# A change to a kernel

A Trainium2 kernel in raw Bass. Each change is traced through the code before it is run; then its result is given, and at the end why.

## The inputs

From the reference program:

~~~python
D_MODEL = 1024
BATCH = 1
SEQ = 512
DEPTH = 2
DEC_BATCH = 8
DEC_SEQ = 8
PAST_LEN = 2048
PAGE_SIZE = 128
N_META = 16
MLA_HEADS = 8
MLA_Q_RANK = 256
MLA_KV_RANK = 128
MLA_NOPE = 64
MLA_ROPE = 32
MLA_V = 64
MLA_SCALE = (MLA_NOPE + MLA_ROPE) ** -0.5
ROPE_THETA = 10000.0
Q_BLOCK = 128
GLA_HEADS = 4
GLA_DK = 32
GLA_DV = 64
GLA_GATE_RANK = 16
GLA_TAU = 16.0
ML_HEADS = 4
ML_DH = 64
ML_WIDTH = ML_HEADS * ML_DH
CONV_W = 4
CHUNK = 64
MIX_WIDTH = MLA_HEADS * MLA_V + GLA_HEADS * GLA_DV + ML_WIDTH
N_EXPERTS = 16
N_GROUPS = 4
E_PER_GROUP = N_EXPERTS // N_GROUPS
TOP_K = 2
D_EXPERT = 256
ALPHA = (2 * DEPTH) ** 0.25
BETA = (8 * DEPTH) ** -0.25
LN_EPS = 1e-5
RMS_EPS = 1e-6
IN_SIZES = (MLA_Q_RANK, MLA_KV_RANK, MLA_ROPE,
            GLA_HEADS * GLA_DK, GLA_HEADS * GLA_DK, GLA_HEADS * GLA_DV, GLA_GATE_RANK, GLA_HEADS * GLA_DV,
            ML_WIDTH, ML_WIDTH, ML_HEADS, ML_HEADS, ML_WIDTH)
D_IN = sum(IN_SIZES)
~~~

The reference program's inputs, by name, type and shape:

~~~text
x_prompt: float32 [1, 512, 1024]
x_sample: float32 [8, 8, 1024]
cache_kv_latent: float32 [2, 160, 128, 128]
cache_k_rope: float32 [2, 160, 128, 32]
state_gla: float32 [2, 8, 4, 32, 64]
state_mlstm_C: float32 [2, 8, 4, 64, 64]
state_mlstm_n: float32 [2, 8, 4, 64]
state_mlstm_m: float32 [2, 8, 4]
state_mlstm_conv: float32 [2, 8, 3, 256]
page_table: int32 [8, 16]
meta_tokens: float32 [16, 1024]
ln_in_g: float32 [1024]
ln_in_b: float32 [1024]
w_in: float32 [2, 1024, 1976]
mla_q_norm: float32 [2, 256]
mla_w_uq: float32 [2, 256, 768]
mla_kv_norm: float32 [2, 128]
mla_w_ukv: float32 [2, 128, 1024]
gla_w_a: float32 [2, 16, 128]
gla_b_a: float32 [2, 128]
gla_norm: float32 [2, 64]
ml_conv_w: float32 [2, 4, 256]
ml_conv_b: float32 [2, 256]
ml_w_q: float32 [2, 4, 64, 64]
ml_w_k: float32 [2, 4, 64, 64]
ml_b_i: float32 [2, 4]
ml_b_f: float32 [2, 4]
ml_norm: float32 [2, 256]
ml_skip: float32 [2, 256]
w_out: float32 [2, 1024, 1024]
ln1_g: float32 [2, 1024]
ln1_b: float32 [2, 1024]
ln2_g: float32 [2, 1024]
ln2_b: float32 [2, 1024]
router_w: float32 [1024, 16]
router_bias: float32 [16]
moe_w_gate: float32 [2, 16, 1024, 256]
moe_w_up: float32 [2, 16, 1024, 256]
moe_w_down: float32 [2, 16, 256, 1024]
~~~

## The kernel

This version passes the check below. Parts that the changes do not touch are left out, as marked.

~~~python
from contextlib import ExitStack
import numpy as np
import concourse.bass as bass
from concourse import mybir
F32 = mybir.dt.float32
I32 = mybir.dt.int32
ALU = mybir.AluOpType
ACT = mybir.ActivationFunctionType
AX = mybir.AxisListType
P = 128
D = 1024
KD = D // P
DEPTH = 2
N_META, SEQ = 16, 512
TP = N_META + SEQ
NSEQ, TS = 8, 8
T = TP + NSEQ * TS
HALF = T // 2
# ... lines 19 to 27 left out
SCALE = float((NOPE + ROPE) ** -0.5)
# ... lines 29 to 32 left out
CONV = 4
C = 66
NCH = TP // C
# ... lines 36 to 38 left out
ALPHA = float((2 * DEPTH) ** 0.25)
LN_EPS, RMS_EPS = 1e-5, 1e-6
NEG = -1.0e30
QT = 16
NQ = TP // QT
NOVER = 2 * T // P
# ... lines 45 to 52 stand in the diff
       ("ml_skip", 2), ("ln1_g", 8), ("ln1_b", 8), ("ln2_g", 8), ("ln2_b", 8)]
VROW, _n = {}, 0
for _k, _w in VEC:
    VROW[_k] = _n
    _n += DEPTH * _w
# ... lines 58 to 60 left out
VW = dict(VEC)
def shape_constants():
# ... lines 63 to 65 left out
    def put(name, a):
        nonlocal n
        a = np.asarray(a, f).reshape(a.shape[0], -1)
        full = np.zeros((P, a.shape[1]), f)
        full[:a.shape[0]] = a
        at[name] = (n, a.shape[1])
        n += a.shape[1]
        out.append(full)
# ... lines 74 to 97 left out
    put("epsln", np.full((P, 1), LN_EPS))
    put("epsrms", np.full((P, 1), RMS_EPS))
# ... lines 100 to 102 left out
    put("rowrem", np.stack([p % ROWS_PAGE + l * POOL * ROWS_PAGE for l in range(DEPTH)], 1))
# ... lines 104 to 114 left out
def build(nc, I, O, at, ncols):
    with ExitStack() as ctx:
# ... lines 117 to 119 left out
        def S(name):
            if name not in sems:
                sems[name] = ctx.enter_context(nc.semaphore(name))
            return sems[name]
# ... lines 124 to 130 left out
        bif = sb("bif", [4, 2 * DEPTH])
        routerw = sb("routerw", [P, KD, E])
        rbias = sb("rbias", [P, E])
        xT = sb("xT", [P, KD, T])
        zT = sb("zT", [P, KD, T])
        mix = sb("mix", [P, KD, T])
        wslot = sb("wslot", [P, NSLOT, KD, P])
        lnr = sb("lnr", [P, T])
        OVN = 28900
        over = sb("over", [P, OVN])
        ps = ctx.enter_context(nc.psum_tensor("ps", [P, 8, 512], F32))
        def col(name, l, k=0):
            r = VROW[name] + (l * VW[name] if name in VW else 0) + k
            return vec[:, r:r + 1]
# ... lines 145 to 147 left out
            def get(self, *dims):
                w = int(np.prod(dims))
                v = over[:, self.n:self.n + w]
                self.n += w
                assert self.n <= OVN, self.n
                if len(dims) == 2:
                    v = v.rearrange("p (a b) -> p a b", b=dims[1])
                elif len(dims) == 3:
                    v = v.rearrange("p (a b c) -> p a b c", b=dims[1], c=dims[2])
                elif len(dims) == 4:
                    v = v.rearrange("p (a b c d) -> p a b c d", b=dims[1], c=dims[2], d=dims[3])
                return v
# ... lines 160 to 167 left out
        cq = base.get(2, T)
        ckv = base.get(T)
        small = base.get(T)
        rec = Area(base.n)
        og = rec.get(2, T)
        gq, gk = og[:, 0, :], og[:, 1, :]
        gv, gr, mv, mo = (rec.get(2, T) for _ in range(4))
        mup = rec.get(2, TP + CONV - 1)
        mus = rec.get(2, NSEQ, TS + CONV - 1)
# ... lines 177 to 179 left out
        mqm = rec.get(2, 2, T)
# ... lines 181 to 185 left out
        tmp1, tmp2, gb = nd[:, 0, 0, :], nd[:, 0, 1, :], nd[:, 1, 0, :]
# ... lines 187 to 203 left out
        ig, fg, rowF, rowm, rowwp, rowe = (mix[0:4, i, :] for i in range(6))
# ... lines 205 to 228 left out
        NPB = 5
        pq = att2.get(NPB, TP)
# ... lines 231 to 242 left out
        assert 2 * KEYS_ROW * LAT <= TP * H and 2 * KEYS_ROW * ROPE <= 2 * T
        psm = att4.get(PAST + 16)
        psT = mix[:, 0:4, :].rearrange("p a b -> p (a b)")[:, 0:17 * P]
# ... lines 246 to 269 left out
        dyn = sb("dyn", [P, NOVER + 1], I32)
        bnst = sb("bnst", [P, TT, 2, 6])
        bnag = sb("bnag", [P, TT, 2])
        rstd = sb("rstd", [P, TT])
# ... lines 274 to 279 stand in the diff
            return sum(1 for c in plan[:g + 1] if c == plan[g])
        rel_sem = {"A": S("released_by_scalar"), "D": S("released_by_vector")}
        filled = S("bank_filled")
        def full(eng, key):
            eng.wait_ge(filled, index[key] + 1)
        def bank(key):
            return ps[:, index[key] % 8, :]
        def rel(ins, key, who):
            assert plan[index[key]] == who, key
            ins.then_inc(rel_sem[who], 1)
# ... lines 290 to 297 left out
        def wseq(l, what, j):
            return l * (len(CHUNKS) + KD) + (j if what == "in" else len(CHUNKS) + j)
        block_ = ctx.enter_context(nc.Block())
        @block_.tensor
        def _(pe):
# ... lines 303 to 312 left out
            def group(key, consumer):
                g = len(plan)
                plan.append(consumer)
                index[key] = g
                if g >= 8:
                    released(g - 8)
                return ps[:, g % 8, :]
            def drained(key):
                released(index[key])
            def done(ins):
                ins.then_inc(filled, 1)
            def tr(out, in_, n):
                return nc.tensor.transpose(out, in_, ident[0:n, 0:n])
            def layer_norm(n):
                for h in range(2):
                    b = group(("mean", n, h), "D")
                    for k in range(KD):
                        i = mm(b[:, 0:HALF], ones, zT[:, k, SH[h]], start=(k == 0), stop=(k == KD - 1))
                    done(i)
                for h in range(2):
                    wait("ln_squared", 2 * n + h + 1)
                    b = group(("var", n, h), "A")
                    for k in range(KD):
                        i = mm(b[:, 0:HALF], ones, xT[:, k, SH[h]], start=(k == 0), stop=(k == KD - 1))
# ... lines 337 to 339 left out
            b = group("vec", "A")
            done(tr(b[:, 0:P], vecrows[:, :], P))
            def to_features(n):
                wait("rows_normed", n + 1)
                for k in range(KD):
                    for x in range(2):
                        b = group(("xin", n, k, x), "DA"[k % 2])
# ... lines 347 to 351 left out
            for l in range(DEPTH):
                barrier(pe, "pe")
                wait("wsmall_loaded", 16 * 5 * (l + 1))
                wait("rec_zeroed", l + 1)
                for h in range(2):
                    b = group(("small", l, h), "A")
# ... lines 358 to 377 stand in the diff
                    for j in range(2):
                        for h in range(2):
                            b = group(("mqk", l, qk, j, h), "A")
                            done(mm(b[:, 0:HALF], wqk[:, qk, j, :], uc[:, j, SH[h]], start=True, stop=True))
                wait("rows_done", l + 1)
                for n, row in enumerate((rowwp, rowe)):
                    for j in range(2):
# ... lines 385 to 392 stand in the diff
                for c in range(NCH + 1):
                    smp = c == NCH
                    n = NS if smp else C
                    cs = slice(c * C, c * C + n)
                    w = 4 * n
                    b = group(("gtok", l, c), "A")
                    for q, src in enumerate((gv[:, 0, cs], gv[:, 1, cs], kt[:, cs])):
                        i = tr(b[0:n, q * P:(q + 1) * P], src, P)
                    done(i)
                    b = group(("vtok", l, c), "A")
                    for q in range(2):
                        i = tr(b[0:n, q * P:(q + 1) * P], mv[:, q, cs], P)
# ... lines 405 to 407 left out
                    b = group(("logw", l, c), "A")
# ... lines 409 to 412 left out
                    for j in range(2):
                        i = mm(b[0:n, 2 * j * n:2 * (j + 1) * n], mk[:, j, cs], mqm[:, j, :, cs], start=True, stop=True)
                    done(i)
                    b = group(("ktok", l, c), "D")
# ... lines 417 to 422 stand in the diff
                        wait("gla_state", (NCH + 1) * l + c)
                    b = group(("go", l, c), "A")
                    for hd in range(GH):
                        r = slice(64 * (hd % 2), 64 * (hd % 2) + 64)
                        o = b[r, (hd // 2) * n:(hd // 2) * n + n]
                        mm(o, gtok[0:n, hd * GV:(hd + 1) * GV], am[0:n, hd * n:(hd + 1) * n], start=True, stop=False)
                        if smp:
                            for s in range(NSEQ):
                                i = mm(o[:, s * TS:(s + 1) * TS], sgs[:, s, :], qm[:, hd, TP + s * TS:TP + (s + 1) * TS],
# ... lines 432 to 441 left out
                            if hd < GH - 1:
                                i.then_inc(S("gla_vm_read"), 1)
                    else:
                        for hd in range(GH):
# ... lines 446 to 451 stand in the diff
                        wait("ml_state", (NCH + 1) * l + c)
                    b = group(("nd", l, c), "A")
                    for hd in range(MH):
                        r = slice(64 * (hd % 2), 64 * (hd % 2) + 64)
                        j = hd // 2
                        for x in range(2):
                            o = b[r, (2 * x + j) * n:(2 * x + j + 1) * n]
                            mm(o, vaug[0:n, hd, x * DH:(x + 1) * DH], qkw[0:n, hd * n:(hd + 1) * n], start=True, stop=False)
                            if smp:
                                for s in range(NSEQ):
                                    i = mm(o[:, s * TS:(s + 1) * TS], cns[:, j, s, x * DH:(x + 1) * DH],
                                           mqw[:, j, hd % 2, TP + s * TS:TP + (s + 1) * TS], start=False, stop=(s == NSEQ - 1))
# ... lines 464 to 466 left out
                    drained(("ktok", l, c))
# ... lines 468 to 482 left out
                    else:
                        b = group(("mu", l, c), "D")
# ... lines 485 to 488 left out
                for j in range(2):
                    for h in range(2):
                        wait("gla_sq", l + 1)
                        b = group(("gn", l, j, h), "A")
                        done(mm(b[:, 0:HALF], block, qm[:, j, SH[h]], start=True, stop=True))
                wait("ml_h", l + 1)
                for j in range(2):
                    for h in range(2):
                        b = group(("mm_", l, j, h), "D")
                        done(mm(b[:, 0:HALF], block, nd[:, 0, j, SH[h]], start=True, stop=True))
# ... lines 499 to 524 left out
                for hd in range(H):
                    r = slice(64 * (hd % 2), 64 * (hd % 2) + 64)
                    if hd == 0:
                        drained(("q", l, 5, 1))
                        drained(("wukT", l, 3))
# ... lines 530 to 539 left out
                drained(("qlat", l, H - 1, 0))
                drained(("qlat", l, H - 1, 1))
                drained(("ctok", l, 8))
                barrier(pe, "pe")
                for step in range(NQ + 3):
# ... lines 545 to 575 left out
                    if step >= 3:
# ... lines 577 to 579 left out
                        drained(("pt", l, i_, (nb - 1) // 4))
# ... lines 581 to 601 left out
                def scores_of(p_):
                    cols = [slice(TP + (2 * p_ + s) * TS, TP + (2 * p_ + s + 1) * TS) for s in range(2)]
                    for s in range(2):
                        drained(("kT", l, p_, s, 3))
                        drained(("kT", l, p_, s, 2))
                        drained(("krT", l, p_, s))
# ... lines 608 to 633 left out
                def latents_of(p_):
                    drained(("psT", l, p_, 4))
                    drained(("psT", l, p_, 3))
# ... lines 637 to 653 left out
                drained(("so", l, NSEQ // 2 - 1))
# ... lines 655 to 661 left out
                drained(("omla", l, 3, 0))
                drained(("omla", l, 3, 1))
                barrier(pe, "pe")
                for m in range(KD):
                    u = wseq(l, "out", m)
                    wait(f"wslot{u % NSLOT}", 16 * (u // NSLOT + 1))
# ... lines 668 to 673 left out
                drained(("out", l, KD - 1, 1))
# ... lines 675 to 706 left out
                def up(e):
                    wait(f"wgu{e % 2}", 32 * ((l * E + e) // 2 + 1))
                    for x in range(2):
                        drained(("xg", l, e, x))
# ... lines 711 to 720 left out
                def down(e):
                    wait(f"wdn{e % 2}", 16 * ((l * E + e) // 2 + 1))
                    drained(("hT", l, e))
# ... lines 724 to 768 left out
        def prompt_pT(eng, l, i_, op, who):
# ... lines 770 to 773 left out
            for x in range(2):
# ... lines 775 to 778 left out
                full(eng, key)
# ... lines 780 to 787 left out
                rel(i, key, who)
        @block_.scalar
        def _(act):
            f_ = nc.scalar.activation
            def sig(ins, name, k=1):
                ins.then_inc(S(name), k)
            def inverse_root(key, out, scale, eps):
                full(act, key)
                rel(f_(out, bank(key)[:, 0:HALF], ACT.Ln, bias=eps, scale=scale), key, "A")
                act.drain()
                return f_(out, out, ACT.Exp, scale=-0.5)
            def copy(key, dst, src, scale=None):
                full(act, key)
                if scale is None:
                    rel(f_(dst, src, ACT.Copy), key, "A")
                else:
                    rel(f_(dst, src, ACT.Copy, scale=scale), key, "A")
            def layer_norm(n):
                for h in range(2):
                    act.wait_ge(S("ln_centred"), 2 * n + h + 1)
                    sig(f_(xT[:, :, SH[h]], zT[:, :, SH[h]], ACT.Square), "ln_squared")
                for h in range(2):
                    sig(inverse_root(("var", n, h), lnr[:, SH[h]], 1.0 / D, cst("epsln")), "ln_root")
            copy("vec", vec[:, :], bank("vec")[:, 0:P])
            act.drain().then_inc(S("vec_ready"), 1)
            def root_of_rows(n):
                act.wait_ge(S("rows_var"), n + 1)
                f_(rstd, bnag[:, :, 1], ACT.Ln, bias=cst("epsln"))
                act.drain()
                sig(f_(rstd, rstd, ACT.Exp, scale=-0.5), "rows_root")
            def to_features(n, g, b, l):
                for k in range(1, KD, 2):
                    for x in range(2):
                        key = ("xin", n, k, x)
                        full(act, key)
                        q = slice(0, 512) if x == 0 else slice(512, T)
                        rel(f_(xT[:, k, q], bank(key)[:, 0:q.stop - q.start], ACT.Identity, bias=col(b, l, k), scale=col(g, l, k)), key, "A")
            root_of_rows(0)
            to_features(0, "ln_in_g", "ln_in_b", 0)
            for l in range(DEPTH):
                barrier(act, "act")
# ... lines 829 to 849 stand in the diff
                sig(f_(rowe, rowe, ACT.Ln, bias=cst("one", 4)), "fgate_ln")
                act.wait_ge(S("ga_abs"), l + 1)
# ... lines 852 to 865 stand in the diff
                            key = ("mqk", l, qk, j, h)
                            b = bank(key)
                            if qk:
                                copy(key, mk[:, j, SH[h]], b[:, 0:HALF], DH ** -0.5)
                            else:
                                full(act, key)
                                f_(mqm[0:64, j, 0, SH[h]], b[0:64, 0:HALF], ACT.Copy)
                                rel(f_(mqm[64:128, j, 1, SH[h]], b[64:128, 0:HALF], ACT.Copy), key, "A")
                for n, dst in enumerate((wpb, enmb)):
                    for j in range(2):
                        for h in range(2):
                            copy(("spread", l, n, j, h), dst[:, j, SH[h]], bank(("spread", l, n, j, h))[:, 0:HALF])
                act.drain().then_inc(S("spread_ready"), 1)
                for c in range(NCH + 1):
                    smp = c == NCH
                    n = NS if smp else C
                    cs = slice(c * C, c * C + n)
                    copy(("gtok", l, c), gtok[0:n, :], bank(("gtok", l, c))[0:n, 0:3 * P])
                    copy(("vtok", l, c), vaug[0:n, :, 0:DH], bank(("vtok", l, c))[0:n, 0:256].rearrange("p (h v) -> p h v", h=MH))
                    key = ("logw", l, c)
                    full(act, key)
                    if c:
                        act.wait_ge(S("kws_done"), (NCH + 1) * l + c)
# ... lines 889 to 900 stand in the diff
                        i = inverse_root(("gn", l, j, h), gv[:, j, SH[h]], 1.0 / GV, cst("epsrms"))
                i.then_inc(S("gla_root"), 1)
                act.wait_ge(S("ml_centred"), l + 1)
                f_(nd[:, 1, :, :], nd[:, 0, :, :], ACT.Square).then_inc(S("ml_hsq"), 1)
# ... lines 905 to 909 left out
                for j in range(4):
                    copy(("wukT", l, j), wukT[:, j, :], bank(("wukT", l, j))[:, 0:P])
                f_(qn[:, 0:2, :], cq, ACT.Square)
                f_(sq, ckv, ACT.Square)
# ... lines 914 to 919 left out
                for m in range(6):
                    if m == 4:
                        act.wait_ge(S("ckv_done"), l + 1)
                    for h in range(2):
                        dst = qn[:, m, SH[h]] if m < 4 else qra[:, m - 4, SH[h]]
                        copy(("q", l, m, h), dst, bank(("q", l, m, h))[:, 0:HALF])
                act.drain().then_inc(S("qra_ready"), 1)
                for hd in range(H):
                    copy(("qlat", l, hd, 1), qlat[:, SH[1], hd], bank(("qlat", l, hd, 1))[:, 0:HALF])
                for t in range(9):
                    n = P if t < 4 else QT
                    copy(("ctok", l, t), ctok[0:n, t, :], bank(("ctok", l, t))[0:n, 0:LAT + ROPE])
                act.drain().then_inc(S("ctok_ready"), 1)
                barrier(act, "act")
                for step in range(NQ + 2):
                    if step < NQ:
# ... lines 936 to 941 left out
                        for x, (a, z) in enumerate(((0, min(W, 512)), (512, W))):
# ... lines 943 to 945 left out
                            full(act, key)
                            i = f_(pq[:, i_ % NPB, a:z], bank(key)[:, 0:z - a], ACT.Exp, bias=nmq[:, i_ % NPB:i_ % NPB + 1],
                                   scale=SCALE, accum_out=smq[:, i_ % NPB, x:x + 1])
                            rel(i, key, "A")
# ... lines 950 to 1022 left out
                def overflow(k, count):
                    with act.If(count > k):
# ... lines 1025 to 1028 left out
                        f_(eh[:, 0, :], ps[:, 2, 0:F], ACT.Exp, scale=-1.0).then_inc(S(f"over_exp_{l}"), 1)
                        act.wait_ge(S(f"over_down_{l}"), k + 1)
                        f_(yt[:, 0, :], ps[:, 4:6, :].rearrange("p b n -> p (b n)"), ACT.Copy).then_inc(S(f"over_y_{l}"), 1)
# ... lines 1032 to 1043 left out
        def _(dve):
            v = nc.vector
            tt, ts_, stt = v.tensor_tensor, v.tensor_scalar, v.scalar_tensor_tensor
            def sig(name):
                dve.drain().then_inc(S(name), 1)
            def copy(key, dst, src):
                full(dve, key)
                rel(v.tensor_copy(dst, src), key, "D")
            def layer_norm(n, g, b, l):
                for h in range(2):
                    key = ("mean", n, h)
                    full(dve, key)
                    z = zT[:, :, SH[h]]
                    i = stt(z, bank(key)[:, 0:HALF].unsqueeze(1).to_broadcast([P, KD, HALF]), -1.0 / D, z, ALU.mult, ALU.add)
                    rel(i, key, "D")
                    sig("ln_centred")
                for h in range(2):
                    dve.wait_ge(S("ln_root"), 2 * n + h + 1)
                    tt(xT[:, :, SH[h]], zT[:, :, SH[h]], lnr[:, SH[h]].unsqueeze(1).to_broadcast([P, KD, HALF]), ALU.mult)
                dve.drain()
                for k in range(KD):
                    ts_(xT[:, k, :], xT[:, k, :], col(g, l, k), col(b, l, k), ALU.mult, ALU.add)
                sig("ln_done")
            def one_over_one_plus(x):
                ts_(x, x, 1.0, None, ALU.add)
                dve.drain()
                v.reciprocal(x, x)
                dve.drain()
            def norm_rows(n):
# ... lines 1073 to 1082 left out
                for t in range(TT):
                    q = rows_of(t)
                    ts_(tok(t, q), tok(t, q), bnag[0:q, t, 0:1], rstd[0:q, t:t + 1], ALU.subtract, ALU.mult)
                sig("rows_normed")
            def to_features(n, g, b, l):
                for k in range(0, KD, 2):
                    for x in range(2):
                        key = ("xin", n, k, x)
                        full(dve, key)
                        q = slice(0, 512) if x == 0 else slice(512, T)
                        rel(ts_(xT[:, k, q], bank(key)[:, 0:q.stop - q.start], col(g, l, k), col(b, l, k), ALU.mult, ALU.add), key, "D")
            v.memset(bnag, 1.0)
            dve.wait_ge(S("const_loaded"), 16)
            v.tensor_copy(tokid, cst("token"))
            sig("token_ids")
            dve.wait_ge(S("x_loaded"), 16 * 5)
            norm_rows(0)
            dve.wait_ge(S("vec_ready"), 1)
# ... lines 1101 to 1113 stand in the diff
                    for k in range(CONV):
                        for o, src in zip(outs, (mup[:, c, k:k + TP], mus[:, c, :, k:k + TS])):
                            w = col("conv_w", l, 2 * k + c)
                            if k == 0:
                                ts_(o, src, w, col("conv_b", l, c), ALU.mult, ALU.add)
                            else:
# ... lines 1120 to 1138 stand in the diff
                v.tensor_tensor_scan(rowF, cst("reset", 4), fg, 0.0, ALU.mult, ALU.add)
                v.tensor_tensor_scan(rowm[:, 0:TP], fg[:, 0:TP], ig[:, 0:TP], 0.0, ALU.add, ALU.max)
                for s in range(NSEQ):
                    q = slice(TP + s * TS, TP + (s + 1) * TS)
                    v.tensor_tensor_scan(rowm[:, q], fg[:, q], ig[:, q], msS[0:4, s:s + 1], ALU.add, ALU.max)
# ... lines 1144 to 1146 left out
                tt(rowt, ig, rowF, ALU.subtract)
                v.tensor_copy(ms0[0:4, 1:NCH], rowm[:, C - 1:TP - C:C])
                dve.drain()
                tt(rowwp[:, 0:TP].rearrange("p (c t) -> p c t", c=NCH), ms0[0:4, :].unsqueeze(2).to_broadcast([4, NCH, C]),
                   rowM[:, 0:TP].rearrange("p (c t) -> p c t", c=NCH), ALU.subtract)
                tt(rowwp[:, TP:T].rearrange("p (c t) -> p c t", c=NSEQ), msS[0:4, :].unsqueeze(2).to_broadcast([4, NSEQ, TS]),
                   rowM[:, TP:T].rearrange("p (c t) -> p c t", c=NSEQ), ALU.subtract)
# ... lines 1154 to 1170 stand in the diff
                    r = slice(GK * hd, GK * hd + GK)
# ... lines 1172 to 1177 stand in the diff
                dve.wait_ge(S("spread_ready"), l + 1)
                for j in range(2):
                    tt(mqw[:, j, :, :], mqm[:, j, :, :], wpb[:, j, :].unsqueeze(1).to_broadcast([P, 2, T]), ALU.mult)
                sig("mqw_done")
                for c in range(NCH + 1):
                    smp = c == NCH
# ... lines 1184 to 1187 left out
                    full(dve, key)
                    rel(tt(am[0:n, 0:w], bank(key)[0:n, 0:w], cst("tri_s" if smp else "tri", n), ALU.mult), key, "D")
                    dve.wait_ge(S("w_ready"), (NCH + 1) * l + c + 1)
                    key = ("qk", l, c)
                    full(dve, key)
                    rel(tt(qkw[0:n, 0:w], bank(key)[0:n, 0:w], wd_[0:n, 0:w], ALU.mult), key, "D")
# ... lines 1194 to 1196 left out
                        wlast_ = ws[0:n, :].unsqueeze(2)
                    else:
                        wlast_ = wd_[0:n, 0:w].rearrange("p (h t) -> p h t", h=4)[:, :, n - 1:n]
                    key = ("ktok", l, c)
                    full(dve, key)
# ... lines 1202 to 1208 stand in the diff
                            if hd >= 2:
                                dve.wait_ge(S("gla_vm_read"), (GH - 1) * l + hd - 1)
                            tt(vm[0:n, hd % 2, :].rearrange("p (s v) -> p s v", s=NSEQ),
                               gtok[0:n, hd * GV:(hd + 1) * GV].unsqueeze(1).to_broadcast([n, NSEQ, GV]), seqm, ALU.mult)
                            sig("gla_vmask")
                        key = ("gs", l, c)
                        full(dve, key)
                        rel(tt(sgs, sgs, bank(key).rearrange("p (s v) -> p s v", s=NSEQ), ALU.add), key, "D")
                        dve.drain()
                        tt(sgs, sgs, geb[:, TP + TS - 1:T:TS].unsqueeze(2).to_broadcast([P, NSEQ, GV]), ALU.mult)
                        sig("gla_state")
                        drained_by_other(dve, ("vtok", l, c))
                        for hd in range(MH):
                            if hd == 2:
                                dve.wait_ge(S("ml_vm_read"), 2 * l + 1)
                            if hd == 3:
                                full(dve, ("mu_c", l, 0))
# ... lines 1226 to 1228 left out
                            if hd in (1, 3):
                                j = hd // 2
                                wl = wpb[:, j, TP + TS - 1:T:TS].unsqueeze(2).to_broadcast([P, NSEQ, 2 * DH])
                                full(dve, ("mu_n", l, j))
                                tt(cns[:, j, :, :], cns[:, j, :, :], wl, ALU.mult)
                                dve.drain()
                                for x, nm in enumerate(("mu_c", "mu_n")):
                                    key = (nm, l, j)
                                    cv = cns[:, j, :, x * DH:(x + 1) * DH]
                                    rel(tt(cv, cv, bank(key).rearrange("p (s v) -> p s v", s=NSEQ), ALU.add), key, "D")
                        sig("ml_state")
                    else:
                        key = ("gs", l, c)
                        full(dve, key)
                        rel(tt(sg, sg, bank(key)[:, 0:GV], ALU.add), key, "D")
                        dve.drain()
                        ts_(sg, sg, geb[:, lastc:lastc + 1], None, ALU.mult)
                        sig("gla_state")
                        key = ("mu", l, c)
                        full(dve, key)
                        b = bank(key)
                        stt(cn[:, 0, :], cn[:, 0, :], wpb[:, 0, lastc:lastc + 1], b[:, 0:P], ALU.mult, ALU.add)
                        rel(stt(cn[:, 1, :], cn[:, 1, :], wpb[:, 1, lastc:lastc + 1], b[:, P:2 * P], ALU.mult, ALU.add), key, "D")
                        sig("ml_state")
                dve.wait_ge(S("chunks_out"), l + 1)
                stt(nd[:, 1, :, :], nd[:, 1, :, :], -1.0, nd[:, 1, :, :], ALU.mult, ALU.max)
                dve.drain()
                tt(nd[:, 1, :, :], nd[:, 1, :, :], enmb, ALU.max)
                dve.drain()
# ... lines 1258 to 1276 stand in the diff
                        full(dve, key)
                        z = nd[:, 0, j, SH[h]]
                        rel(stt(z, bank(key)[:, 0:HALF], -1.0 / DH, z, ALU.mult, ALU.add), key, "D")
                sig("ml_centred")
                dve.wait_ge(S("ml_root"), l + 1)
                for j in range(2):
                    stt(mix[:, 6 + j, :], nd[:, 0, j, :], col("ml_norm", l, j), mk[:, j, :], ALU.mult, ALU.mult)
                dve.drain()
                for j in range(2):
                    stt(mix[:, 6 + j, :], uc[:, j, :], col("ml_skip", l, j), mix[:, 6 + j, :], ALU.mult, ALU.add)
                barrier(dve, "dve")
                dve.wait_ge(S("pages_table_loaded"), 16 * 8 * (l + 1))
                ts_(idx, ptab, float(ROWS_PAGE), cst("rowrem")[:, l:l + 1], ALU.mult, ALU.add)
# ... lines 1290 to 1295 left out
                for k in range(2):
                    stt(cq[:, k, :], cq[:, k, :], col("q_norm", l, k), lnr[:, :], ALU.mult, ALU.mult)
                sig("cq_done")
                stt(ckv, ckv, col("kv_norm", l), qra[:, 0, :], ALU.mult, ALU.mult)
                sig("ckv_done")
                for m in range(6, 8):
                    for h in range(2):
                        copy(("q", l, m, h), qrb[:, m - 6, SH[h]], bank(("q", l, m, h))[:, 0:HALF])
# ... lines 1304 to 1313 left out
                for a in range(4):
                    v.tensor_copy(qrM[32 * a:32 * a + 32, a, :, :], qr0[0:ROPE, TP:T, :])
                for hd in range(H):
                    copy(("qlat", l, hd, 0), qlat[:, SH[0], hd], bank(("qlat", l, hd, 0))[:, 0:HALF])
                barrier(dve, "dve")
                for step in range(NQ + 3):
                    if step < NQ:
                        i_ = step
                        W = QT * (i_ + 1)
                        sl = i_ % NPB
                        for x, (a, z) in enumerate(((0, min(W, 512)), (512, W))):
# ... lines 1325 to 1334 left out
                    if 1 <= step <= NQ:
                        i_ = step - 1
                        W = QT * (i_ + 1)
                        sl = i_ % NPB
# ... lines 1339 to 1347 left out
                        prompt_pT(dve, l, step - 2, v.tensor_copy, "D")
# ... lines 1349 to 1634 left out
        def _(sp):
            def ld(dst, src, name):
                return sp.dma_start(dst, src, allow_slow_non_contiguous=True).then_inc(S(name), 16)
            def load_slot(u):
                per = len(CHUNKS) + KD
                l, j = u // per, u % per
                if u >= NSLOT:
                    sp.wait_ge(filled, index[wlast[u - NSLOT]] + 1)
# ... lines 1643 to 1682 left out
            for l in range(DEPTH):
# ... lines 1684 to 1707 left out
                sp.wait_ge(S("gla_state"), (NCH + 1) * (l + 1))
                sp.wait_ge(S("ml_state"), (NCH + 1) * (l + 1))
# ... lines 1710 to 1805 left out
def kernel(**inputs):
# ... lines 1807 to 1813 left out
    ins["consts"] = nc.dram_tensor("in_consts", table.shape, _mybir.dt.float32, kind="ExternalInput").ap()
    for name in _INS:
        a = _np.ascontiguousarray(inputs[name])
        arrays["in_" + name] = a
        ins[name] = nc.dram_tensor("in_" + name, a.shape, _mybir.dt.from_np(a.dtype), kind="ExternalInput").ap()
# ... lines 1819 to 1823 left out
~~~

## The check

Each version is built for the chip and then run in the instruction-level simulator with its race detector on. The run must end, and the outputs must be finite and agree with the reference within bounds. A version can fail by a data race, a semaphore race, a deadlock, NaN or inf, wrong values, a read of memory that it has not written, or a refusal by the build. The simulator fills memory that was never written with NaN and refuses most reads of bytes that still belong to an earlier tile.

## Change 1, to the kernel above

~~~diff
--- before.py
+++ after.py
@@ -45,8 +45,9 @@
 NTILE = E + NOVER
 SH = [slice(0, HALF), slice(HALF, T)]
 COL = dict(cq=0, ckv=256, kr=384, gq=416, gk=544, gv=672, ga=928, gr=944, mu=1200, mv=1456, mi=1712, mo=1720)
-CHUNKS = [("cq", 0), ("cq", 1), ("ckv", 0), ("gq", 0), ("gk", 0), ("mu", 0), ("mu", 1), ("gv", 0), ("gv", 1),
-          ("gr", 0), ("gr", 1), ("mv", 0), ("mv", 1), ("mo", 0), ("mo", 1)]
+CHUNKS = [("mu", 0), ("mu", 1), ("gq", 0), ("gk", 0), ("gv", 0), ("gv", 1), ("mv", 0), ("mv", 1),
+          ("gr", 0), ("gr", 1), ("mo", 0), ("mo", 1), ("cq", 0), ("cq", 1), ("ckv", 0)]
+EARLY = 8
 NSLOT = 4
 SMALL = 104
 VEC = [("q_norm", 2), ("kv_norm", 1), ("b_a", 1), ("gla_norm", 1), ("conv_w", 8), ("conv_b", 2), ("ml_norm", 2),
@@ -274,6 +275,15 @@
         x_rows = nc.dram_tensor("x_rows", [T, D], F32, kind="Internal").ap()
         y_rows = nc.dram_tensor("y_rows", [NTILE * P, D], F32, kind="Internal").ap()
         slot_token = nc.dram_tensor("slot_token", [NTILE * P, 1], I32, kind="Internal").ap()
+        def projection(j):
+            name, part = CHUNKS[j]
+            return dict(cq=cq, gv=gv, gr=gr, mv=mv, mo=mo)[name][:, part, :] if name not in ("ckv", "gq", "gk") \
+                else dict(ckv=ckv, gq=gq, gk=gk)[name]
+        def late_halves(c):
+            n = 2 * (len(CHUNKS) - EARLY)
+            two = n - (NCH + 1)
+            first = 2 * c if c < two else two + c
+            return [(x, EARLY + (first + x) // 2, (first + x) % 2) for x in range(2 if c < two else 1)]
         plan = []
         index = {}
         def nth(g):
@@ -358,20 +368,25 @@
                     for k in range(KD):
                         i = mm(b[0:SMALL, 0:HALF], wsm[:, k, :], xT[:, k, SH[h]], start=(k == 0), stop=(k == KD - 1))
                     done(i)
-                for j, (name, part) in enumerate(CHUNKS):
+                def project(j, h):
                     u = wseq(l, "in", j)
                     wait(f"wslot{u % NSLOT}", 16 * (u // NSLOT + 1))
-                    for h in range(2):
-                        b = group(("in", l, j, h), "DA"[h] if name != "mu" else "A")
-                        for k in range(KD):
-                            i = mm(b[:, 0:HALF], wslot[:, u % NSLOT, k, :], xT[:, k, SH[h]], start=(k == 0), stop=(k == KD - 1))
-                        done(i)
+                    b = group(("in", l, j, h), "DA"[h] if CHUNKS[j][0] != "mu" else "A")
+                    for k in range(KD):
+                        i = mm(b[:, 0:HALF], wslot[:, u % NSLOT, k, :], xT[:, k, SH[h]], start=(k == 0), stop=(k == KD - 1))
+                    done(i)
                     wlast[u] = ("in", l, j, 1)
+                for j in range(2):
+                    project(j, 0)
+                    project(j, 1)
                 wait("rec_loaded", 16 * 13 * (l + 1))
                 drained(("small", l, 1))
                 for h in range(2):
                     b = group(("ga", l, h), "D")
                     done(mm(b[:, 0:HALF], wa[64:64 + GR, :], small[64:64 + GR, SH[h]], start=True, stop=True))
+                for j in range(2, EARLY):
+                    project(j, 0)
+                    project(j, 1)
                 wait("conv_done", l + 1)
                 wait("wqk_loaded", 16 * 8 * (l + 1))
                 for qk in range(2):
@@ -385,8 +400,8 @@
                         for h in range(2):
                             b = group(("spread", l, n, j, h), "A")
                             done(mm(b[:, 0:HALF], cst("pairsel", 4)[:, j * P:(j + 1) * P], row[:, SH[h]], start=True, stop=True))
-                drained(("in", l, len(CHUNKS) - 1, 0))
-                drained(("in", l, len(CHUNKS) - 1, 1))
+                drained(("in", l, EARLY - 1, 0))
+                drained(("in", l, EARLY - 1, 1))
                 wait("gla_inputs", l + 1)
                 wait("mqw_done", l + 1)
                 wait("states_ready", l + 1)
@@ -417,6 +432,8 @@
                     for q in range(2):
                         i = tr(b[0:n, q * P:(q + 1) * P], mk[:, q, cs], P)
                     done(i)
+                    late = late_halves(c)
+                    project(*late[0][1:])
                     drained(("gtok", l, c))
                     drained(("ga_s", l, c))
                     if c and not smp:
@@ -446,6 +463,8 @@
                             i = mm(b[32 * hd:32 * hd + 32, 0:GV], gtok[0:n, 2 * P + GK * hd:2 * P + GK * hd + GK],
                                    gtok[0:n, hd * GV:(hd + 1) * GV], start=True, stop=True, tile_position=(0, 32 * hd))
                     done(i)
+                    if len(late) > 1:
+                        project(*late[1][1:])
                     drained(("vtok", l, c))
                     drained(("qk", l, c))
                     if c and not smp:
@@ -829,21 +848,16 @@
                 for h in range(2):
                     copy(("small", l, h), small[0:SMALL, SH[h]], bank(("small", l, h))[0:SMALL, 0:HALF])
                 act.drain().then_inc(S("small_ready"), 1)
-                for j, (name, part) in enumerate(CHUNKS):
-                    dst = dict(cq=cq, gv=gv, gr=gr, mv=mv, mo=mo).get(name)
-                    dst = dst[:, part, :] if dst is not None else dict(ckv=ckv, gq=gq, gk=gk).get(name)
-                    if name == "mu":
-                        copy(("in", l, j, 0), mup[:, part, CONV - 1:CONV - 1 + HALF], bank(("in", l, j, 0))[:, 0:HALF])
-                        b = bank(("in", l, j, 1))
-                        full(act, ("in", l, j, 1))
-                        f_(mup[:, part, CONV - 1 + HALF:CONV - 1 + TP], b[:, 0:TP - HALF], ACT.Copy)
-                        rel(f_(mus[:, part, :, CONV - 1:], b[:, TP - HALF:HALF].rearrange("p (s t) -> p s t", s=NSEQ), ACT.Copy),
-                            ("in", l, j, 1), "A")
-                        if part == 1:
-                            act.drain().then_inc(S("mu_ready"), 1)
-                    else:
-                        copy(("in", l, j, 1), dst[:, SH[1]], bank(("in", l, j, 1))[:, 0:HALF])
-                act.drain().then_inc(S("in_half_ready"), 1)
+                for part in range(2):
+                    copy(("in", l, part, 0), mup[:, part, CONV - 1:CONV - 1 + HALF], bank(("in", l, part, 0))[:, 0:HALF])
+                    b = bank(("in", l, part, 1))
+                    full(act, ("in", l, part, 1))
+                    f_(mup[:, part, CONV - 1 + HALF:CONV - 1 + TP], b[:, 0:TP - HALF], ACT.Copy)
+                    rel(f_(mus[:, part, :, CONV - 1:], b[:, TP - HALF:HALF].rearrange("p (s t) -> p s t", s=NSEQ), ACT.Copy),
+                        ("in", l, part, 1), "A")
+                act.drain().then_inc(S("mu_ready"), 1)
+                def projected(j):
+                    copy(("in", l, j, 1), projection(j)[:, SH[1]], bank(("in", l, j, 1))[:, 0:HALF])
                 act.wait_ge(S("fgate_abs"), l + 1)
                 f_(rowe, rowe, ACT.Exp, scale=-1.0)
                 act.drain()
@@ -852,14 +866,21 @@
                 f_(tmp1, tmp1, ACT.Exp, scale=-1.0)
                 act.drain()
                 sig(f_(tmp1, tmp1, ACT.Ln, bias=cst("one")), "ga_ln")
+                projected(2)
+                projected(3)
+                act.drain().then_inc(S("in_half_ready"), 1)
                 act.wait_ge(S("conv_sum"), l + 1)
                 sig(f_(wpb, uc, ACT.Exp, scale=-1.0), "conv_exp")
+                projected(4)
                 act.wait_ge(S("rows_logs"), l + 1)
                 f_(rowwp, rowwp, ACT.Exp)
                 sig(f_(rowe, rowm, ACT.Exp, scale=-1.0), "rows_exp")
+                projected(5)
                 act.wait_ge(S("ga_cum"), l + 1)
                 f_(geb, tmp2, ACT.Exp, scale=1.0 / TAU)
                 sig(f_(gb, tmp2, ACT.Exp, scale=-1.0 / TAU), "ga_decay")
+                projected(6)
+                projected(7)
                 for qk in range(2):
                     for j in range(2):
                         for h in range(2):
@@ -889,12 +910,18 @@
                     i = f_(wd_[0:n, 0:4 * n], bank(key)[0:n, 0:4 * n], ACT.Exp)
                     rel(i, key, "A")
                     act.drain().then_inc(S("w_ready"), 1)
+                    late = late_halves(c)
+                    if late[0][2] == 1:
+                        projected(late[0][1])
                     copy(("go", l, c), og[:, :, cs], bank(("go", l, c))[:, 0:2 * n].rearrange("p (j t) -> p j t", j=2))
+                    if len(late) > 1:
+                        projected(late[1][1])
                     copy(("nd", l, c), nd[:, :, :, cs], bank(("nd", l, c))[:, 0:4 * n].rearrange("p (x j t) -> p x j t", x=2, j=2))
+                    if c == 5:
+                        f_(mix[:, 4:6, :], gr, ACT.Exp, scale=-1.0).then_inc(S("gr_exp"), 1)
+                        f_(mo, mo, ACT.Exp, scale=-1.0).then_inc(S("mo_exp"), 1)
                 act.drain().then_inc(S("chunks_out"), 1)
                 act.wait_ge(filled, index[("nd", l, NCH)] + 1)
-                f_(mo, mo, ACT.Exp, scale=-1.0).then_inc(S("mo_exp"), 1)
-                f_(mqm[:, 0, :, :], gr, ACT.Exp, scale=-1.0).then_inc(S("gr_exp"), 1)
                 f_(qm[:, 0:2, :], og, ACT.Square).then_inc(S("gla_sq"), 1)
                 for j in range(2):
                     for h in range(2):
@@ -1101,13 +1128,23 @@
             to_features(0, "ln_in_g", "ln_in_b", 0)
             for l in range(DEPTH):
                 barrier(dve, "dve")
-                for j, (name, part) in enumerate(CHUNKS):
-                    dst = dict(cq=cq, gv=gv, gr=gr, mv=mv, mo=mo).get(name)
-                    dst = dst[:, part, :] if dst is not None else dict(ckv=ckv, gq=gq, gk=gk).get(name)
-                    if name != "mu":
-                        copy(("in", l, j, 0), dst[:, SH[0]], bank(("in", l, j, 0))[:, 0:HALF])
+                def projected(j):
+                    copy(("in", l, j, 0), projection(j)[:, SH[0]], bank(("in", l, j, 0))[:, 0:HALF])
                 dve.wait_ge(S("rec_loaded"), 16 * 13 * (l + 1))
                 dve.wait_ge(S("rec_zeroed"), l + 1)
+                dve.wait_ge(S("rows_moved"), 32 * (l + 1))
+                ts_(fg, fg, bif[:, DEPTH + l:DEPTH + l + 1], None, ALU.add)
+                ts_(ig, ig, bif[:, l:l + 1], None, ALU.add)
+                dve.drain()
+                stt(rowe, fg, -1.0, fg, ALU.mult, ALU.max)
+                sig("fgate_abs")
+                for h in range(2):
+                    key = ("ga", l, h)
+                    full(dve, key)
+                    rel(ts_(gb[:, SH[h]], bank(key)[:, 0:HALF], col("b_a", l), None, ALU.add), key, "D")
+                dve.drain()
+                stt(tmp1, gb, -1.0, gb, ALU.mult, ALU.max)
+                sig("ga_abs")
                 dve.wait_ge(S("mu_ready"), l + 1)
                 for c in range(2):
                     outs = (uc[:, c, 0:TP], uc[:, c, TP:T].rearrange("p (s t) -> p s t", s=NSEQ))
@@ -1120,19 +1157,7 @@
                                 stt(o, src, w, o, ALU.mult, ALU.add)
                         dve.drain()
                 sig("conv_sum")
-                for h in range(2):
-                    key = ("ga", l, h)
-                    full(dve, key)
-                    rel(ts_(gb[:, SH[h]], bank(key)[:, 0:HALF], col("b_a", l), None, ALU.add), key, "D")
-                dve.drain()
-                stt(tmp1, gb, -1.0, gb, ALU.mult, ALU.max)
-                sig("ga_abs")
-                dve.wait_ge(S("rows_moved"), 32 * (l + 1))
-                ts_(fg, fg, bif[:, DEPTH + l:DEPTH + l + 1], None, ALU.add)
-                ts_(ig, ig, bif[:, l:l + 1], None, ALU.add)
-                dve.drain()
-                stt(rowe, fg, -1.0, fg, ALU.mult, ALU.max)
-                sig("fgate_abs")
+                projected(2)
                 dve.wait_ge(S("fgate_ln"), l + 1)
                 stt(fg, fg, 0.0, rowe, ALU.min, ALU.subtract)
                 dve.drain()
@@ -1154,17 +1179,20 @@
                 sig("rows_logs")
                 for hd in range(MH):
                     ts_(negM[:, hd, :], rowM, cst("negid", 4)[:, hd:hd + 1], None, ALU.mult)
-                dve.wait_ge(S("rows_exp"), l + 1)
-                sig("rows_done")
+                projected(3)
                 dve.wait_ge(S("ga_ln"), l + 1)
                 stt(gb, gb, 0.0, tmp1, ALU.min, ALU.subtract)
                 dve.drain()
                 v.tensor_tensor_scan(tmp2, cst("reset"), gb, 0.0, ALU.mult, ALU.add)
                 sig("ga_cum")
+                projected(4)
                 dve.wait_ge(S("conv_exp"), l + 1)
                 one_over_one_plus(wpb)
                 tt(uc, uc, wpb, ALU.mult)
                 sig("conv_done")
+                projected(5)
+                dve.wait_ge(S("rows_exp"), l + 1)
+                sig("rows_done")
                 dve.wait_ge(S("ga_decay"), l + 1)
                 dve.wait_ge(S("in_half_ready"), l + 1)
                 for hd in range(GH):
@@ -1172,6 +1200,8 @@
                     stt(qm[r, hd, :], gq[r, :], GK ** -0.5, geb[r, :], ALU.mult, ALU.mult)
                 tt(kt, gk, gb, ALU.mult)
                 sig("gla_inputs")
+                projected(6)
+                projected(7)
                 for j in range(2):
                     v.tensor_copy(cns[:, j, :, DH:2 * DH], nst[:, j, :].unsqueeze(2).to_broadcast([P, NSEQ, DH]))
                 sig("states_ready")
@@ -1202,7 +1232,17 @@
                     i = tt(kws[0:n, :, :], bank(key)[0:n, 0:256].rearrange("p (h d) -> p h d", h=MH), wlast_.to_broadcast([n, MH, DH]), ALU.mult)
                     rel(i, key, "D")
                     sig("kws_done")
+                    late = late_halves(c)
+                    if late[0][2] == 0:
+                        projected(late[0][1])
                     seqm = cst("seqmask", NS).unsqueeze(2).to_broadcast([NS, NSEQ, DH])
+                    if c == 6:
+                        dve.wait_ge(S("gr_exp"), l + 1)
+                        one_over_one_plus(mix[:, 4:6, :])
+                        tt(mix[:, 4:6, :], mix[:, 4:6, :], gr, ALU.mult)
+                    if c == 7:
+                        dve.wait_ge(S("mo_exp"), l + 1)
+                        one_over_one_plus(mo)
                     if smp:
                         drained_by_other(dve, ("gtok", l, c))
                         for hd in range(GH):
@@ -1258,19 +1298,14 @@
                 v.reciprocal(nd[:, 1, :, :], nd[:, 1, :, :])
                 dve.drain()
                 tt(nd[:, 0, :, :], nd[:, 0, :, :], nd[:, 1, :, :], ALU.mult)
-                dve.wait_ge(S("mo_exp"), l + 1)
-                one_over_one_plus(mo)
+                dve.drain()
                 tt(nd[:, 0, :, :], nd[:, 0, :, :], mo, ALU.mult)
                 sig("ml_h")
-                dve.wait_ge(S("gr_exp"), l + 1)
-                sl = mqm[:, 0, :, :]
-                one_over_one_plus(sl)
-                tt(sl, sl, gr, ALU.mult)
                 dve.wait_ge(S("gla_root"), l + 1)
                 for j in range(2):
                     stt(og[:, j, :], og[:, j, :], col("gla_norm", l), gv[:, j, :], ALU.mult, ALU.mult)
                 dve.drain()
-                tt(mix[:, 4:6, :], og, sl, ALU.mult)
+                tt(mix[:, 4:6, :], mix[:, 4:6, :], og, ALU.mult)
                 for j in range(2):
                     for h in range(2):
                         key = ("mm_", l, j, h)
~~~

### Trace

1. Hunks in order.
 - CHUNKS is permuted: mu is j=0,1; gq, gk are 2,3; gv 4,5; mv 6,7; gr 8,9; mo 10,11; cq 12,13; ckv 14. EARLY=8.
 - `projection` and `late_halves` are new helpers.
 - PE: mu projections, then ga, then j=2..7. The wait before the chunk loop moves to j=7. One or two late halves go into each chunk.
 - ACT: mu copies come first, `projected(2..7)` is spread among the gate steps, and late copies enter the chunks. `gr_exp` (now into mix[:, 4:6]) and `mo_exp` are raised at c==5.
 - DVE: the fgate and ga blocks move ahead of the convolution, copies are spread out, `rows_done` is raised later, and the gates are finished at c==6 and c==7. The tail multiplies mix[:, 4:6] by og.

2. Does `late_halves` cover every late half exactly once? NCH = 528/66 = 8, so n = 14 and two = 14-9 = 5.
 - c=0 gives (8,0),(8,1); c=4 gives (12,0),(12,1).
 - c=5 has first=10, giving (13,0); c=6 gives (13,1); c=7 gives (14,0); c=8 gives (14,1).
 That makes 14 halves with none repeated. For c<5, late[0] has h=0 and late[1] has h=1.

3. `rel_sem` only counts, so each consumer must release in plan order.
 - Early plan: small 0,1 (A); in0, in1 at 2..5 (A); ga 6,7 (D); in2 8,9; in3 10,11; in4 12,13; in5 14,15; in6 16,17; in7 18,19; mqk 20..27 (A); spread 28..35 (A).
 - ACT releases small, in0, in1, then h1 of 2..7, then mqk, then spread. DVE releases ga, then h0 of 2..7. Both match.
 - Chunk, PE: ktok, late0, go, the gs products, late1, nd. ACT for c<5: logw, go, late1, nd. For c=6 and c=8, late0 has h=1 and ACT copies it before go, as planned.
 - DVE copies an h=0 late0 after ktok and before gs. The counts agree.

4. Can the early part block on banks?
 - g=14 (in5 h0) waits for g=6, ga0. DVE releases it after `rows_moved` and `fgate_abs`, needing nothing beyond g=7.
 - g=16 needs g=8: `projected(2)`, after `conv_sum`, which needs `mu_ready`, sent before any ACT gate wait.
 - g=17 needs g=9: ACT after `ga_abs`, already sent by DVE. g=18 needs g=10: DVE after `fgate_ln`, the first gate result on ACT.
 - `conv_done` needs `ga_ln`, g=12 and `conv_exp`; ACT reaches that after in3 h1, g=11. All are filled before PE waits on `conv_done`.
 - g=22 needs DVE `projected(5)`, right after `conv_done`. g=24 needs `projected(6)`, after `rows_exp`, `ga_decay` and `in_half_ready`. ACT gives those using at most g=15, and waits for mqk only later. No cycle.

5. Bank cycles in the chunks. With 12 groups for c<5, late0 (place 6) reuses the previous nd, go the previous mu, late1 this chunk's vtok, and, if the left-out group of `ga_s` comes after logw, nd this logw. The next ktok reuses late1, which ACT frees after go. None waits on a result PE has yet to issue. At c=8 the extra late0 makes mu_n of j=1 place 13, which reuses ktok, freed before `kws_done`.

6. The weight slots. u=12 waits at `sp.wait_ge(filled, index[wlast[u - NSLOT]] + 1)` for in8 h1, which is now inside chunk 0. `wlast` stores half 1 and is complete before the SP block is traced. Is SP then held up before it issues something that chunk 0 or PE's earlier waits need?
 - PE waits for `rec_loaded` after j=1 and for `wqk_loaded` before mqk, and DVE needs `rows_moved` before ga.
 - If all fifteen slot loads stood ahead of the rec loads on SP, load 6 would wait for in2, and in2 for `rec_loaded`: a hang.
 The lines giving the issue order (1643 to 1682, 1684 to 1707) are left out, as are those that move the rows. This stays open.

7. Early readers. DVE reads gq and gk in `stt(qm...)` and `tt(kt, gk, gb...)`. Half 1 is closed by `in_half_ready`, raised on an ACT drain after `projected(3)`. Half 0 is DVE's own, with drains between. PE reads gv and mv after `drained(("in", l, EARLY - 1, 0))` and its twin; each release sits on the copy itself, so the count covers j=4..7.

8. At c==5 ACT reads gr and mo whole. Their last half-0 write is DVE's in11 at c=3. ACT at c=5 waits for `kws_done` >= 9l+5, the fifth one, raised by a drain in c=4. That drain follows the c=3 copy in DVE order, so it is covered. ACT's own half-1 copy at c=3 is followed by the drains that raise `w_ready` at c=4 and c=5.

9. mix[:, 4:6] now holds a gate during the chunks, yet `rowwp` and `rowe` are mix[0:4, 4] and mix[0:4, 5]. Is either still live? The printed reader is the spread matmul, and ACT copied those banks behind `filled` before chunk 0. The omitted logw operands and the `ws` writer (409 to 412 and 1194 to 1196) cannot be checked. The printed names `negM`, `rowM` and `rowt` are separate from these two.

10. Finishing the gates. At c==6 DVE waits for `gr_exp` l+1, raised by ACT after nd(5). nd(5) needs only chunk-5 work that DVE has already passed, so no cycle forms. `one_over_one_plus` drains between its operations and before the product. At c==7 `mo_exp` covers the in-place Exp. The tail has a new `dve.drain()` between the two writes of nd, and a drain before `tt(mix[:, 4:6], mix[:, 4:6], og, ...)`. All operands are SBUF fp32 with matching [128, 2, T] shapes.

11. Moving ga before the convolution writes gb and tmp1, parts of nd, while mup, mus and uc are still needed. mup and mus have their own `rec.get`; the definitions of nd and uc are left out. The swap is safe unless they share bytes, which the printed lines do not show. og overlaps gq and gk, but og is first written after `gla_inputs`, which PE awaits before the chunks.

12. `rows_done` now follows `conv_done` on DVE, and PE waits in that same order. It is raised after `rows_exp`. cq and ckv are complete by c=7 (DVE) and c=8 (ACT), ahead of the attention-side reads: ACT drains for `chunks_out`, and PE has consumed the releases.

13. Weighing. No printed line yields a fault. The riskiest new access is ACT's c==5 read of gr and mo, closed by the `kws_done` wait at count 9l+5. The remaining risk is a hang from SP's unseen issue order (step 6), followed by an unseen reader of mix rows 4 and 5. The forecast is a pass.

Verdict before the run: it passes the check (chance of passing: 73 in 100).

### Result

The version passed the check.

## Why change 1 passed

A near version failed with a data race:

~~~text
RaceCondition: Single-core race (core 0)
READ(over) without proper synchronization with prior op WRITE(over) which is DVE instruction #185, but this READ is only synchronized with DVE instructions through #184.
Prior Instruction I-9138 : DVE TensorTensor out=[dt.float32@over_set+20182:[[28900, 128], [1, 1184]]] in=[dt.float32@over_set+20182:[[28900, 128], [1, 1184]], dt.float32@over_set+21366:[[28900, 128], [1, 1184]]] op=AluOpType.mult 
Current Instruction I-9139 : DVE TensorTensor out=[dt.float32@over_set+20182:[[28900, 128], [1, 1184]]] in=[dt.float32@over_set+20182:[[28900, 128], [1, 1184]], dt.float32@over_set+7104:[[28900, 128], [1, 1184]]] op=AluOpType.mult 
~~~

From that version to this one:

~~~diff
--- before.py
+++ after.py
@@ -1299,4 +1299,5 @@
                 dve.drain()
                 tt(nd[:, 0, :, :], nd[:, 0, :, :], nd[:, 1, :, :], ALU.mult)
+                dve.drain()
                 tt(nd[:, 0, :, :], nd[:, 0, :, :], mo, ALU.mult)
                 sig("ml_h")
~~~

The riskiest place is the tail after the chunks. `tt(nd[:, 0, :, :], nd[:, 0, :, :], nd[:, 1, :, :], ALU.mult)` writes the tensor that `tt(nd[:, 0, :, :], nd[:, 0, :, :], mo, ALU.mult)` then reads, both on the Vector engine. Before the change, `one_over_one_plus(mo)` stood between them, and its two `dve.drain()` calls also separated these products. The change moves that call to `c == 7`, so those drains go with it. The added `dve.drain()` restores the order.

The near version lacks just that line. Its message names the pair: I-9138 writes 1184 elements at `over_set+20182`, and I-9139 reads them, synchronized with DVE only through #184 when it needs #185. The operand at 21366 is `nd[:, 1]` (20182 + 1184), and the one at 7104 is `mo`.

The deciding rule comes from the message: program order on DVE does not order a read after a write for the checker. The Trainium skill's page on VectorE perf modes agrees: the automatic pipeline flush does not make a same-engine read-after-write safe, and stale tail columns were measured on trn2. This pair on a chip: not run.

The trace in hindsight. The forecast was right. Step 10 decided it, but only in a clause: "a new `dve.drain()` between the two writes of nd". It did not say that the drains inside the moved `one_over_one_plus(mo)` used to separate the pair, and step 13 ranked the `c==5` read of gr and mo as riskiest instead. Step 5 rests on left-out lines: "nd this logw" needs the unseen place of `ga_s`, and place 13 for mu_n needs the unseen order of the sample groups. Steps 6, 9 and 11 left doubts open. The pass shows no hang from the load order, and no reported conflict over mix rows 4 and 5 or over the earlier gb and tmp1 writes, in the simulator.

To carry over. When a block is moved out from between two dependent operations on the Vector engine, check which drains inside it also ordered those neighbours, and whether an explicit drain replaces them.
